# A change to a kernel

A Trainium2 kernel in raw Bass. Each change is traced through the code before it is run; then its result is given, and at the end why.

## The inputs

From the reference program:

~~~python
D_MODEL = 1024
BATCH = 1
SEQ = 256
DEPTH = 2
N_MIXERS = 2
N_ATTN_LAYERS = (DEPTH + 1) // 2
N_HGRN_LAYERS = DEPTH // 2
ATT_HEADS = 16
ATT_HEAD_DIM = 64
ATT_KV_HEADS = 2
Q_LORA_RANK = 256
IDX_HEADS = 8
IDX_DIM = 128
INDEX_TOPK = 256
Q_BLOCK = 128
ATT_KV_DIM = ATT_KV_HEADS * ATT_HEAD_DIM
ATT_IN_DIM = Q_LORA_RANK + 2 * ATT_KV_DIM + IDX_DIM + IDX_HEADS
HGRN_EXPAND = 128
HGRN_HEADS = D_MODEL // HGRN_EXPAND
HGRN_F_DIM = HGRN_HEADS * HGRN_EXPAND
HGRN_V_DIM = D_MODEL // HGRN_HEADS
HGRN_CHUNK = 64
HGRN_IN_DIM = 2 * HGRN_F_DIM + D_MODEL + D_MODEL
D_FF = -(-8 * D_MODEL // (3 * 256)) * 256
ROPE_THETA = 500000.0
ATT_ROT_DIM = ATT_HEAD_DIM // 4
IDX_ROT_DIM = IDX_DIM // 4
DEEPNORM_ALPHA = (2 * DEPTH) ** 0.25
DEEPNORM_BETA = (8 * DEPTH) ** -0.25
LN_EPS = 1e-5
RMS_EPS = 1e-6
DEPTH_2 = 1
CHUNK = 64
GLA_HEADS = 4
GLA_DK = 128
GLA_DV = 256
GLA_LOWRANK = 16
GLA_GATE_TEMP = 16.0
MLA_HEADS = 8
MLA_Q_LORA = 384
MLA_KV_LORA = 256
MLA_NOPE = 128
def setup_inputs(seed=0):
    out = dict(first_inputs(seed))
    for name, value in second_inputs(seed + 1).items():
        if name != "x":
            out[name + "_2"] = value
    return out
def setup_inputs(seed=0):
    import zlib
    import numpy as np
    out = dict(_drawn_inputs(seed))
    spreads = {}
    factors = {'att_g_cq': 7.5,
     'att_g_ik': 7.673,
     'att_b_ik': 8.0,
     'hgrn_g_norm': 7.647,
     'gla_norm_2': 27.536,
     'q_norm_2': 8.0,
     'kv_norm_2': 8.0,
     'b_gate_2': 8.0,
     'post_mix_norm_2': 3.307,
     'pre_ffn_norm_2': 3.423,
     'post_ffn_norm_2': 17.106,
     'b_a2_2': 3.976}
    for name, (base, spread) in spreads.items():
        noise = np.random.default_rng([zlib.crc32(name.encode()), seed]).standard_normal(out[name].shape)
        drawn = base * np.exp(spread * noise) if base else spread * noise
        out[name] = __import__('jax').numpy.asarray(drawn.astype(out[name].dtype))
    for name, factor in factors.items():
        out[name] = (out[name] * factor).astype(out[name].dtype)
    return out
~~~

## The kernel

This version passes the check below. Parts that the changes do not touch are left out, as marked.

~~~python
import math
import numpy as np
import concourse.bass as bass
from concourse import mybir
from contextlib import ExitStack
F32 = mybir.dt.float32
F32R = mybir.dt.float32r
BF16 = mybir.dt.bfloat16
I32 = mybir.dt.int32
ALU = mybir.AluOpType
ACT = mybir.ActivationFunctionType
AX = mybir.AxisListType
T = 256
D = 1024
P = 128
# ... lines 16 to 27 left out
CH = 64
NCH = T // CH
LEVELS = [128, 64, 32, 16, 8, 4, 2, 1]
MASKED = [0] + LEVELS[2:]
# ... lines 32 to 39 left out
SCRATCH, LINE = 8192, 512
# ... lines 41 to 44 left out
        self.sem, self.n, self.read = sem, 0, {}
    def up(self, k=1):
        self.n += k
        return k
    def now(self):
        return self.n
    def due(self, engine, k=1):
        self.read[id(engine)] = self.read.get(id(engine), 0) + k
        return self.read[id(engine)]
# ... lines 54 to 138 left out
def build(nc, A, out, marks):
    ctx = ExitStack()
    at = [SCRATCH + 128]
    with ctx:
        def sb(name, shape, dt=F32):
            at[0] = -(-(at[0] + math.prod(shape[1:]) * (2 if dt == BF16 else 4)) // 32) * 32
            return ctx.enter_context(nc.sbuf_tensor(name, shape, dt))
        def sem(name):
            return ctx.enter_context(nc.semaphore(name))
# ... lines 148 to 154 left out
        with nc.sbuf_tensor("stage", [P, RING, ROW], F32) as stage:
# ... lines 156 to 161 left out
        xh = sb("xh", [P, KD, T], F32R)
# ... lines 163 to 180 left out
        with nc.sbuf_tensor("arena", [P, ARENA], F32) as arena:
            pass
        with ExitStack() as placed:
            def inside(name, blocks, dt=F32R):
                return placed.enter_context(nc.sbuf_tensor(name, [P, blocks, T], dt))
            inside("below_oh", 24, F32)
            oh, ol, mixed_l, lat_h = inside("oh", KD), inside("ol", KD), inside("mixed_l", KD), inside("lat_h", 5)
            placed.enter_context(nc.sbuf_tensor("below_lat_l", [P, 18080 - 13568], F32))
# ... lines 189 to 191 left out
        def cut(at, *shape):
            n = math.prod(shape)
            assert at + n <= ARENA
            ap = arena[:, at:at + n]
            if len(shape) == 2:
                ap = ap.rearrange("p (a b) -> p a b", a=shape[0])
            if len(shape) == 3:
                ap = ap.rearrange("p (a b c) -> p a b c", a=shape[0], b=shape[1])
            if len(shape) == 4:
                ap = ap.rearrange("p (a b c d) -> p a b c d", a=shape[0], b=shape[1], c=shape[2])
            return ap
# ... lines 203 to 218 left out
        lg = [cut(at, 2, 3 * P) for at in (13216, 13984, 12288)]
# ... lines 220 to 222 left out
        causal = cut(17824, P)
        pos_i, pos_t = small[:, 126:128].bitcast(I32), trig_t[:, 0, :].bitcast(I32)
        ang24 = cut(12544, 2, 48)
        row_i, col_i, xor_i = (cut(13312 + j * CH, CH).bitcast(I32) for j in range(3))
        row_f, col_f, apart, far, ge = (*(cut(13504 + j * CH, CH) for j in range(4)), cut(13760, 6, CH))
        hv, hgate = cut(0, 2, D), cut(2048, 4, 2, T)
# ... lines 229 to 238 stand in the diff
        kdec, tk = cut(11264, GH, T), cut(12288, 2, NREST)
        gqh = cut(13728, 3, GH, T)
        z, nz = cut(11264, GH * T), cut(13728, GH * T)
        at_g = cut(16800, 2, 3 * P)
        ha, fl = sbias[0:GLR, 0:T], sbias[:, T:T + 24].rearrange("p (h f) -> p h f", h=GH)
        g_sq, g_rs, g_tmp = cut(9216, 2, T), cut(10240, 2, T), cut(10752, 512)
# ... lines 245 to 250 left out
        ps = ctx.enter_context(nc.psum_tensor("ps", [P, 8, 512], F32))
# ... lines 252 to 255 left out
        hi_done, lo_done, used = sem("hi_done"), sem("lo_done"), sem("used")
        act_step, dve_step, pool_step = Signal(sem("act_step")), Signal(sem("dve_step")), Signal(sem("pool_step"))
        def signals(names):
            return [Signal(sem(n)) for n in names.split()]
        consts, reduced, xt_ps, xt_done, xh_done, x_ready, nh_done, nx_ready = signals(
            "consts reduced xt_ps xt_done xh_done x_ready nh_done nx_ready")
        gains_in = sem("gains_in")
        y0_ps, y1_ps, var_ready, rs_ready, xn_ready, x2_ready, h2_ready = signals(
            "y0_ps y1_ps var_ready rs_ready xn_ready x2_ready h2_ready")
        gu_ps, tp_ps, hh_done, v0_ps = signals("gu_ps tp_ps hh_done v0_ps")
        numbers, trig_done, reduced_t, trig_t_done = signals("numbers trig_done reduced_t trig_t_done")
        first_hi, first_lo = signals("first_hi first_lo")
        QUARTER = TW // 4
        cqh_done, sq_done, ss_ps, rs_cq, iq_ps, iq_done, q_ps, q1_rot, q1_done, kr_done, kis_ready, k_rot = signals(
            "cqh_done sq_done ss_ps rs_cq iq_ps iq_done q_ps q1_rot q1_done kr_done kis_ready k_rot")
        kd_ps, kpad_done, scored = signals("kd_ps kpad_done scored")
        ki_var, ki_rstd, cq_ready, kd_ready, kt_ps, kt_ready = signals(
            "ki_var ki_rstd cq_ready kd_ready kt_ps kt_ready")
        iq_rot, iqt_ps, iqt_done, ix_ps, relu_done, q_copied, taken, best = signals(
            "iq_rot iqt_ps iqt_done ix_ps relu_done q_copied taken best")
        q_rot, qt_ps, qt_done, sel_done = signals("q_rot qt_ps qt_done sel_done")
        lg_ps, nmx_ready, p_ready, pn_ready, pt_ps, pts_done, ot_ps, oh_done = signals(
            "lg_ps nmx_ready p_ready pn_ready pt_ps pts_done ot_ps oh_done")
# ... lines 279 to 286 stand in the diff
            "ga_ps ga_at go_ps go_sq go_sum go_mean go_rs ya_done g_normed")
        lat_scaled, kx_done, lat_ps, lat_hi, lat_lo, krot_done, kn_ps, m_a, m_d = signals(
            "lat_scaled kx_done lat_ps lat_hi lat_lo krot_done kn_ps m_a m_d")
        ml_ps, ml_read, mx_done, mp_done, mr_done, mn_done, mt_ps, mt_done, mo_ps, oh_up, ol_up = signals(
            "ml_ps ml_read mx_done mp_done mr_done mn_done mt_ps mt_done mo_ps oh_up ol_up")
        FIRST = dict(marks)
        t_wo, t_ffn0, t_hi, t_hx, t_hwo, t_ffn1 = (FIRST[k] for k in ("wo", "ffn0", "hi", "hx", "hwo", "ffn1"))
        t_rest, t_gv, t_gq, t_gk, t_gg, t_gate, t_uq, t_ukv, t_gwo, t_mwo, t_out, t_ffn2 = (FIRST[k] for k in (
            "rest", "gv", "gq", "gk", "gg", "gate", "uq", "ukv", "gwo", "mwo", "out", "ffn2"))
        stationary = {0, *(t_hx + i for i, (x, j) in enumerate(HX) if x != "g"), *range(t_gq, t_ukv), *range(t_gwo, t_out),
                      *(base + f for base in (t_ffn0, t_ffn1, t_ffn2) for f in range(2 * BY_TOKEN, NF))}
# ... lines 298 to 303 left out
        def load(sp, n):
            if n >= RING:
                sp.wait_ge(used, n - RING + 1)
# ... lines 307 to 312 left out
        def hi(act, n):
            act.wait_ge(stage_in[ring(n)], come[n])
            part = (0, KD * IW if n == 1 else TW)
            nc.scalar.activation(tile_of(wh, n, *part), tile_of(stage, n, *part), ACT.Copy).then_inc(hi_done, 1)
        def lo(pool, n):
            pool.wait_ge(hi_done, n + 1)
            nc.gpsimd.tensor_tensor(tile_of(wl, n), tile_of(stage, n), tile_of(wh, n).bitcast(F32), ALU.subtract
            ).then_inc(lo_done, 1)
# ... lines 321 to 325 left out
        V = nc.vector
# ... lines 327 to 337 left out
        def tile_a(pe, n, b, kt=KD, width=256, m_cols=(0, 128), x0=0, done=True, fresh=None, src=None, only=None):
# ... lines 339 to 350 left out
            if done:
                last.then_inc(used, 1)
            return last
        def tile_b(pe, n, outs, kt=KD, width=256, cols=256, done=True, fresh=None):
# ... lines 355 to 363 left out
            if done:
                last.then_inc(used, 1)
# ... lines 366 to 376 left out
        def setup_pool(pool):
            nc.gpsimd.memset(ident[:], 0.0).then_inc(pool_step.sem, pool_step.up())
            pool.wait_ge(pool_step.sem, pool_step.now())
# ... lines 380 to 382 left out
            nc.gpsimd.memset(restart[:], 1.0).then_inc(pool_step.sem, pool_step.up())
            pool.wait_ge(pool_step.sem, pool_step.now())
            nc.gpsimd.memset(restart[:, 0:T:CH], 0.0)
            nc.gpsimd.memset(mbias[:], 0.0).then_inc(pool_step.sem, pool_step.up())
            pool.wait_ge(pool_step.sem, pool_step.now())
# ... lines 388 to 391 left out
            nc.gpsimd.memset(causal, 3.4e38).then_inc(pool_step.sem, pool_step.up())
            pool.wait_ge(pool_step.sem, pool_step.now())
# ... lines 394 to 396 left out
        def setup_pool2(pool):
            nc.gpsimd.iota(row_i, [[0, CH]], base=0, channel_multiplier=1)
            nc.gpsimd.iota(col_i, [[1, CH]], base=0, channel_multiplier=0).then_inc(numbers.sem, numbers.up())
# ... lines 400 to 416 left out
        def step(dve, ins):
            ins.then_inc(dve_step.sem, dve_step.up())
            dve.wait_ge(dve_step.sem, dve_step.now())
# ... lines 420 to 454 left out
        def setup_dve2(dve):
# ... lines 456 to 472 left out
            for x in (apart, row_f):
                V.tensor_scalar(far, x, float(CH), float(-CH), ALU.is_ge, ALU.mult).then_inc(dve_step.sem, dve_step.up())
                dve.wait_ge(dve_step.sem, dve_step.now())
                V.tensor_tensor(x, x, far, ALU.add).then_inc(dve_step.sem, dve_step.up())
# ... lines 477 to 491 left out
            V.tensor_tensor(top, lb_x[:, 0:8], lb_x[:, 8:16], ALU.add).then_inc(dve_step.sem, dve_step.up())
# ... lines 493 to 499 left out
            V.tensor_tensor(lb, lb_x[:, 0:8], lb_x[:, 8:16], ALU.add).then_inc(dve_step.sem, dve_step.up())
# ... lines 501 to 503 left out
            V.tensor_scalar(one_lb, lb, -1.0, 1.0, ALU.mult, ALU.add).then_inc(dve_step.sem, dve_step.up())
# ... lines 505 to 510 left out
        def setup_x_act(act):
# ... lines 512 to 514 left out
            for c in range(4):
                nc.scalar.activation(two(xh, c), two(x_raw, c), ACT.Copy).then_inc(xh_done.sem, xh_done.up())
# ... lines 517 to 524 left out
        def x_lo(dve, c, src):
            dve.wait_ge(xh_done.sem, xh_done.due(dve))
            V.tensor_tensor(two(xl, c), two(src, c), two(xh, c).bitcast(F32), ALU.subtract
            ).then_inc(x_ready.sem, x_ready.up())
        def rope(engine, step, done, scratch, x, cs, heads, half):
# ... lines 530 to 535 left out
            engine.tensor_tensor(m[3], lo_, sin, ALU.mult).then_inc(step.sem, step.up())
            engine.wait_ge(step.sem, step.now())
            engine.tensor_tensor(lo_, m[0], m[1], ALU.subtract)
            engine.tensor_tensor(up, m[2], m[3], ALU.add).then_inc(done.sem, done.up())
            engine.wait_ge(done.sem, done.now())
        def rope_ps(dve, done, x, cos, sin, half, to, m_ps, m_sb, scale=None):
# ... lines 542 to 551 left out
            V.tensor_tensor(to[..., half:2 * half], m_ps[1], m_sb[1], ALU.add).then_inc(done.sem, done.up())
# ... lines 553 to 563 left out
        def dsa_pe(pe):
            pe.wait_ge(consts.sem, consts.due(pe, 2))
            keep_warm(7, 12)
            for c in range(4):
                pe.wait_ge(first_lo.sem, c + 1)
                pe.wait_ge(x_ready.sem, x_ready.due(pe))
# ... lines 570 to 574 left out
            last.then_inc(used, 1)
# ... lines 576 to 582 left out
            last.then_inc(used, 1)
# ... lines 584 to 718 left out
        def attend_act(act, pairs, scale, outputs):
            def exps(i):
                act.wait_ge(nmx_ready.sem, nmx_ready.due(act))
                for e in range(2):
                    for t, (c0, c1) in enumerate(((0, P), (P, 3 * P))):
                        at = 8 + 8 * (i % 2) + 2 * e + t
# ... lines 725 to 741 left out
        def attend_dve(dve, pairs, scale, bias, outputs):
            def masked(i):
# ... lines 744 to 747 left out
                for e in range(2):
                    for t, (c0, c1) in enumerate(((0, P), (P, 3 * P))):
                        at = 12 + 8 * (i % 2) + 2 * e + t
# ... lines 751 to 753 left out
            def normalised(i):
                dve.wait_ge(p_ready.sem, p_ready.due(dve))
                at = 24 + 8 * (i % 2)
# ... lines 757 to 860 left out
        def dsa_dve(dve):
# ... lines 862 to 940 left out
            dve.wait_ge(used, 5)
# ... lines 942 to 950 left out
            mask = ps[:, 0, 0:3 * P]
# ... lines 952 to 957 left out
            def outputs(i):
                V.tensor_tensor(xl[:, i, :], ps[:, 6 + i % 2, 0:T], xh[:, i, :].bitcast(F32), ALU.subtract
                ).then_inc(x_ready.sem, x_ready.up())
            attend_dve(dve, HEADS // 2, HD ** -0.5, sbias[:], outputs)
        def dsa_pool(pool):
# ... lines 963 to 967 left out
            gp = nc.gpsimd
# ... lines 969 to 971 left out
            gp.tensor_tensor(m[3], lo_, sin, ALU.mult).then_inc(pool_step.sem, pool_step.up())
            pool.wait_ge(pool_step.sem, pool_step.now())
            gp.tensor_tensor(lo_, m[0], m[1], ALU.subtract)
            gp.tensor_tensor(up, m[2], m[3], ALU.add).then_inc(k_rot.sem, k_rot.up())
# ... lines 976 to 998 left out
        def flip_dve(dve, t, bank):
            for b in range(2):
# ... lines 1001 to 1003 left out
                ).then_inc(x_ready.sem, x_ready.up())
# ... lines 1005 to 1023 left out
        def layer_norm_dve(dve, t, bank, g, b_, gains, done):
# ... lines 1025 to 1036 left out
            for b in range(2):
                c = slice(b * 512, (b + 1) * 512)
                V.scalar_tensor_tensor(out=x_res[:, t, c], in0=ps[:, bank + b, :], scalar=root_of(t),
                                       in1=gain[b_][:, c], op0=ALU.mult, op1=ALU.add).then_inc(done.sem, done.up())
        def rms_add_dve(dve, t, bank, g, gains, done):
# ... lines 1042 to 1044 left out
            V.scalar_tensor_tensor(out=var_of(t), in0=mean_of(t), scalar=mean_of(t), in1=var_of(t),
                                   op0=ALU.mult, op1=ALU.add).then_inc(var_ready.sem, var_ready.up())
# ... lines 1047 to 1051 left out
            for b in range(2):
                x = x_res[:, t, b * 512:(b + 1) * 512]
                V.scalar_tensor_tensor(out=x, in0=ps[:, bank + b, :], scalar=root_of(t), in1=x,
                                       op0=ALU.mult, op1=ALU.add).then_inc(done.sem, done.up())
# ... lines 1056 to 1075 left out
        def arrived(dve, t, base):
            if t == 0:
                dve.wait_ge(y0_ps.sem, y0_ps.due(dve))
            else:
                dve.wait_ge(used, base)
# ... lines 1081 to 1085 left out
        def ffn_pe(pe, base, G, TP, flip, src=None, after=None):
# ... lines 1087 to 1096 left out
            def turn(p):
                pe.wait_ge(h_mul.sem, mul + 2 * p + 2)
                for f in range(2):
                    for t in range(2):
                        o = (2 * f + t) * P
                        last = nc.tensor.transpose(ps[:, TP + p, o:o + P], hp[:, p, t, f * P:(f + 1) * P], ident[:])
                last.then_inc(tp_ps.sem, tp_ps.up())
            def hidden(f):
# ... lines 1105 to 1112 left out
                last.then_inc(used, 1)
            for i in range(4):
                if i < 2:
                    pe.wait_ge(x_ready.sem, x_ready.due(pe))
# ... lines 1117 to 1126 left out
            for i in range(4):
                if i < 2:
                    pe.wait_ge(x_ready.sem, x_ready.due(pe))
                product(base + i, 1).then_inc(used, 1)
# ... lines 1131 to 1136 left out
            def down(j, t, halves=(0, 1)):
                pe.wait_ge(h_ready.sem, ready + j + 1)
                return rows_t(pe, base + NF + j, t, G + 2 - 2 * t, 2 * j, 2 * j, j == 0, j == PAIRS - 1, (hh, hl), halves)
            for j in range(PAIRS - 4):
# ... lines 1141 to 1145 left out
                down(j, 1).then_inc(used, 1)
# ... lines 1147 to 1149 left out
            for j in range(PAIRS - 4, PAIRS):
                if src is hs and j == PAIRS - 1:
                    down(j, 1, (0,))
                    flip_pe(pe, 0, G + 2, src)
                    down(j, 1, (1,)).then_inc(used, 1)
                elif src is None and j == PAIRS - 1:
                    down(j, 1, (0,)).then_inc(y1_ps.sem, y1_ps.up())
                    down(j, 1, (1,)).then_inc(used, 1)
                else:
                    down(j, 1).then_inc(used, 1)
# ... lines 1160 to 1163 left out
        def ffn_act(act, base, TP, G):
            nc.scalar.preload_act_table(ACT.Silu)
            mul = h_mul.seen(act)
            def turned_up(p):
                act.wait_ge(tp_ps.sem, tp_ps.due(act))
                nc.scalar.activation(hh[:, 2 * p:2 * p + 2, :], bank2(TP + p), ACT.Copy).then_inc(hh_done.sem, hh_done.up())
            def block_up(f):
                act.wait_ge(h_mul.sem, mul + f + 1)
                nc.scalar.activation(hh[:, f, :], slot(hp, f), ACT.Copy).then_inc(hh_done.sem, hh_done.up())
            for p in range(BY_TOKEN):
                n = base + 2 * p
                for t in range(2):
                    if t == 0:
                        act.wait_ge(gu_ps.sem, gu_ps.due(act))
                    else:
                        act.wait_ge(used, n + 2)
# ... lines 1180 to 1184 left out
            for f in range(2 * BY_TOKEN, NF):
                act.wait_ge(used, base + f + 1)
# ... lines 1187 to 1197 left out
        def ffn_dve(dve, base, TP, G):
# ... lines 1199 to 1203 left out
            def block_low(f):
                dve.wait_ge(hh_done.sem, hh_done.due(dve))
                ins = V.tensor_tensor(hl[:, f, :], slot(hp, f), hh[:, f, :].bitcast(F32), ALU.subtract)
# ... lines 1207 to 1220 left out
                ).then_inc(h_mul.sem, h_mul.up())
                if f == 2 * BY_TOKEN + 1:
                    turned_low(BY_TOKEN - 1)
                if f > 2 * BY_TOKEN:
                    block_low(f - 1)
            block_low(NF - 1)
# ... lines 1227 to 1235 stand in the diff
            for j in range(4):
                if j < 2:
                    pe.wait_ge(x_ready.sem, x_ready.due(pe))
                last = rows_t(pe, t_hi + j, 0, 4, 2 * j, 2 * j, j == 0, j == 3)
                if j == 2:
                    flip_pe(pe, 1, 0, x_res)
            last.then_inc(v0_ps.sem, v0_ps.up())
            for j in range(4):
                if j < 2:
                    pe.wait_ge(x_ready.sem, x_ready.due(pe))
                rows_t(pe, t_hi + j, 1, 6, 2 * j, 2 * j, j == 0, j == 3).then_inc(used, 1)
            def f_tile(j):
                if j:
                    pe.wait_ge(grown.sem, 7 * (j - 1) + 1)
                tile_a(pe, t_hx + HX.index(("f", j)), 0)
            def x_tile(n):
                kind, j = HX_X[n]
                if n >= 2:
                    pe.wait_ge(x_done.sem, n - 1)
                b = 1 + n % 2
                if kind == "q":
                    tile_a(pe, t_hx + HX.index((kind, j)), b)
# ... lines 1258 to 1266 stand in the diff
                def chunks(column, k_, q_):
                    for c in range(NCH):
# ... lines 1269 to 1275 stand in the diff
                for l in range(1, 6):
                    pe.wait_ge(grown.sem, 7 * j + l)
                    pe.wait_ge(carried.sem, 7 * j + l)
                    chunks(6 - l, ks[l], qs[l])
                pe.wait_ge(grown.sem, 7 * j + 6)
                pe.wait_ge(carried.sem, 7 * j + 6)
                pe.wait_ge(cross_ready.sem, h)
                for i in range(2):
                    c = 2 * i * CH
                    mm(ps[0:CH, 7, P + i * CH:P + (i + 1) * CH], ks[6][:, c:c + CH], qs[6][:, c + CH:c + 2 * CH], start=True, stop=True)
                pe.wait_ge(grown.sem, 7 * j + 7)
                pe.wait_ge(carried.sem, 7 * j + 7)
                mm(ps[:, 7, 0:P], ks[7][:, 0:P], qs[7][:, P:T], start=True, stop=True).then_inc(levels_ps.sem, levels_ps.up())
            def values(h):
                pe.wait_ge(at_ready.sem, h + 1)
                pe.wait_ge(cross_ready.sem, h + 1)
                j, e = h // 2, h % 2
                if e == 0:
                    pe.wait_ge(normed.sem, j)
                else:
                    pe.wait_ge(squared.sem, h)
                o_ = [ps[:, 6, e * T + t * P:e * T + (t + 1) * P] for t in range(2)]
                val = [hv[:, t, h * P:(h + 1) * P] for t in range(2)]
                mm(o_[0], at_h[:, e, 0, :], val[0], start=True, stop=True)
                mm(o_[1], at_h[:, e, 2, :], val[0], start=True, stop=False)
                mm(o_[1], at_h[:, e, 1, :], val[1], start=False, stop=True).then_inc(av_ps.sem, av_ps.up())
            def turn(j):
                pe.wait_ge(normed.sem, j + 1)
                for e in range(2):
                    for t in range(2):
                        last = nc.tensor.transpose(ps[:, TURNED[j], e * T + t * P:e * T + (t + 1) * P],
                                                   hgate[:, j, t, e * P:(e + 1) * P], ident[:])
                last.then_inc(xt_ps.sem, xt_ps.up())
            def out_rows(j, t, halves=(0, 1)):
                return rows_t(pe, t_hwo + j, t, 2 if t else 4, 2 * j, 2 * j, j == 0, j == 3, halves=halves)
# ... lines 1311 to 1314 left out
            for j in range(2):
                f_tile(j + 1)
                scores(2 * j)
                if j:
                    values(2 * j - 1)
                x_tile(2 * j + 3)
                scores(2 * j + 1)
                values(2 * j)
                x_tile(2 * j + 4)
            f_tile(3)
# ... lines 1325 to 1351 stand in the diff
                out_rows(j, 1).then_inc(used, 1)
                if j == 2:
                    flip_pe(pe, 0, 4, x_res)
        def grow(l, d):
            x = lev[:, l * LEV + d:l * LEV + d + 2 * (2 * T - d)]
# ... lines 1357 to 1360 left out
        def total(l):
            at = 2 * T - (2 * T >> (l - 1)) if l else 0
            return ps[:, 3 if l else 0, at:at + (2 * T >> l)]
        def hgrn_act(act):
# ... lines 1365 to 1367 left out
            def sigmoid(n, source, to, done):
                if n < t_hwo - 1:
                    hi_until(act, n + 4)
                act.wait_ge(used, n + 1)
# ... lines 1372 to 1384 left out
            def x_gate(n):
                sigmoid(t_hx + HX.index(HX_X[n]), ps[:, 1 + n % 2, :], sig[:, n % 2, :], x_sig)
            def carries(j):
                for l in range(1, 8):
                    d = 1 << (l - 1)
                    if l == 1:
                        act.wait_ge(based.sem, j + 1)
                    else:
                        act.wait_ge(grown.sem, 7 * j + l - 1)
                        act.wait_ge(carried.sem, carried.now())
                    nc.scalar.activation(carry(l, d), carry(l - 1, d), ACT.Copy).then_inc(carried.sem, carried.up())
            def crossing(h):
                act.wait_ge(levels_ps.sem, h + 1)
# ... lines 1398 to 1408 stand in the diff
                    at = h % 4 * 2 + t
                    ins = nc.scalar.activation(o_sq[:, h % 2 * 2 + t, :], ps[:, 6, h % 2 * T + t * P:h % 2 * T + (t + 1) * P],
                                               ACT.Square, accum_out=small[:, at:at + 1])
                ins.then_inc(squared.sem, squared.up())
            def roots(j):
                act.wait_ge(squared.sem, 2 * j + 2)
                at = j % 2 * 4
                nc.scalar.activation(small[:, 8 + at:12 + at], small[:, at:at + 4], ACT.Ln, scale=1.0 / P, bias=eps[:, 1:2]
                ).then_inc(act_step.sem, act_step.up())
                act.wait_ge(act_step.sem, act_step.now())
                nc.scalar.activation(small[:, 16 + at:20 + at], small[:, 8 + at:12 + at], ACT.Exp, scale=-0.5
                ).then_inc(hg_rs.sem, hg_rs.up())
            def uppers(j):
                act.wait_ge(xt_ps.sem, xt_ps.due(act))
                nc.scalar.activation(two(xh, j), bank2(TURNED[j]), ACT.Copy, scale=gt[:, 43:44]
                ).then_inc(xh_done.sem, xh_done.up())
            f_gate(0)
            x_gate(0)
            carries(0)
            x_gate(1)
            x_gate(2)
            for j in range(2):
                f_gate(j + 1)
                crossing(2 * j)
                if j:
                    squares(2 * j - 1)
                    roots(j - 1)
                x_gate(2 * j + 3)
                crossing(2 * j + 1)
                squares(2 * j)
                carries(j + 1)
                x_gate(2 * j + 4)
            f_gate(3)
            crossing(4)
# ... lines 1443 to 1466 stand in the diff
        def hgrn_dve(dve):
            V.memset(at_h, 0.0).then_inc(dve_step.sem, dve_step.up())
            for t in range(2):
                if t == 0:
                    dve.wait_ge(v0_ps.sem, v0_ps.due(dve))
                else:
                    dve.wait_ge(used, t_hi + 4)
                for c in range(2):
                    V.tensor_copy(hv[:, t, c * 512:(c + 1) * 512], ps[:, 4 + 2 * t + c, :]).then_inc(hg_v.sem, hg_v.up())
            def totals(j):
                dve.wait_ge(f_sig.sem, j + 1)
                if j > 0:
                    dve.wait_ge(at_ready.sem, min(2 * j - 1, 4))
                for l in range(6):
                    step(dve, V.tensor_reduce(total(l + 1), total(l).rearrange("p (n a) -> p n a", a=2), AX.X, ALU.mult))
            def x_product(n):
                kind, j = HX_X[n]
                dve.wait_ge(x_sig.sem, n + 1)
                to = hq[:, j % 3, :] if kind == "q" else hgate[:, j, :, :].rearrange("p t c -> p (t c)")
                V.tensor_tensor(to, ps[:, 1 + n % 2, :], sig[:, n % 2, :], ALU.mult).then_inc(x_done.sem, x_done.up())
            def growth(j):
                dve.wait_ge(levels_ps.sem, 2 * j)
                dve.wait_ge(x_done.sem, HX_X.index(("q", j)) + 1)
                V.tensor_scalar(lev[:, 2 * T:4 * T], ps[:, 0, :], -1.0, 1.0, ALU.mult, ALU.add)
                V.tensor_tensor(lev[:, 0:2 * T], hq[:, j % 3, :], ps[:, 0, :], ALU.mult).then_inc(based.sem, based.up())
                dve.wait_ge(based.sem, based.now())
                for l in range(1, 8):
                    d = 1 << (l - 1)
                    if l > 1:
                        dve.wait_ge(grown.sem, grown.now())
                        dve.wait_ge(carried.sem, 7 * j + l - 1)
                    n = 2 * T // (2 * d)
                    by = total(l - 1).rearrange("p (n a) -> p a n", a=2).unsqueeze(3).to_broadcast([P, 2, n, d])
# ... lines 1500 to 1520 stand in the diff
                for e in range(2):
                    for t in range(2):
                        x = hgate[:, j, t, e * P:(e + 1) * P]
                        at = 16 + j % 2 * 4 + 2 * e + t
                        ins = V.scalar_tensor_tensor(out=x, in0=ps[:, 6, e * T + t * P:e * T + (t + 1) * P],
                                                     scalar=small[:, at:at + 1], in1=x, op0=ALU.mult, op1=ALU.mult)
                ins.then_inc(normed.sem, normed.up())
            def lowers(j):
                dve.wait_ge(xh_done.sem, xh_done.due(dve))
                V.scalar_tensor_tensor(out=two(xl, j), in0=bank2(TURNED[j]), scalar=gt[:, 43:44], in1=two(xh, j).bitcast(F32),
                                       op0=ALU.mult, op1=ALU.subtract).then_inc(x_ready.sem, x_ready.up())
            totals(0)
            x_product(0)
            growth(0)
            x_product(1)
            x_product(2)
            for j in range(2):
                if j:
                    place(2 * j - 1)
                mask(2 * j)
                place(2 * j)
                totals(j + 1)
                if j:
                    norm(j - 1)
                x_product(2 * j + 3)
                growth(j + 1)
                mask(2 * j + 1)
                x_product(2 * j + 4)
# ... lines 1549 to 1570 stand in the diff
                root_act(act, t, which)
                if t:
                    hi_until(act, first + 8)
                if double:
                    pre_act(act, t, banks[t])
                if t == 0:
# ... lines 1577 to 1589 left out
        def gla_pe(pe, flip):
# ... lines 1591 to 1641 left out
            def scores(h):
                b = ps[:, 4 + h % 2, :]
                k_ = kdec[:, h, :]
                mm(b[0:CH, 0:T], k_[:, 0:CH], gqh[:, 0, h, :], start=True, stop=True)
                mm(b[CH:P, CH:T], k_[:, CH:P], gqh[:, 1, h, CH:T], start=True, stop=True)
                mm(b[0:CH, T:T + P], k_[:, P:P + CH], gqh[:, 2, h, P:T], start=True, stop=True)
                mm(b[CH:P, T + CH:T + P], k_[:, P + CH:T], gq[:, h, P + CH:T], start=True, stop=True).then_inc(ga_ps.sem, ga_ps.up())
            def values(h):
                pe.wait_ge(ga_at.sem, ga_at.due(pe))
                for j in range(2):
                    o_ = ps[:, 6 + h % 2, j * T:(j + 1) * T]
                    c = h * GV + j * P
                    mm(o_[:, 0:P], gv[:, 0, c:c + P], at_g[:, h % 2, 0:P], start=True, stop=True)
                    mm(o_[:, P:T], gv[:, 0, c:c + P], at_g[:, h % 2, P:T], start=True, stop=False)
                    last = mm(o_[:, P:T], gv[:, 1, c:c + P], at_g[:, h % 2, T:T + P], start=False, stop=True)
                last.then_inc(go_ps.sem, go_ps.up())
# ... lines 1658 to 1692 left out
        def gla_act(act):
            for o in range(GATES_AT):
# ... lines 1695 to 1707 left out
                act.wait_ge(used, n + 1)
# ... lines 1709 to 1713 left out
                elif j < 4:
                    nc.scalar.activation(gk[:, 2 * j - 4:2 * j - 2, :], b, ACT.Copy).then_inc(b2_a.sem, b2_a.up())
# ... lines 1716 to 1734 left out
            def gate(j):
                hi_until(act, t_gate + j + 4)
                act.wait_ge(used, t_gate + j + 1)
# ... lines 1738 to 1748 left out
            def squares(h):
                act.wait_ge(go_ps.sem, go_ps.due(act))
                nc.scalar.activation(g_sq[:, h % 2, :], ps[:, 6 + h % 2, 0:T], ACT.Square)
                nc.scalar.activation(ps[:, 3, T:2 * T], ps[:, 6 + h % 2, T:2 * T], ACT.Square
                ).then_inc(go_sq.sem, go_sq.up())
# ... lines 1754 to 1760 left out
            def uppers(h):
                act.wait_ge(xt_done.sem, xt_done.due(act))
                nc.scalar.activation(two(xh, h), two(sg, h), ACT.Copy).then_inc(nh_done.sem, nh_done.up())
# ... lines 1764 to 1778 left out
        def turned(dve, done, m, x1, x2, cos, sin, to):
# ... lines 1780 to 1784 left out
            for e in range(2):
                for x, (y, by, op) in enumerate(((x1, m1, ALU.subtract), (x2, m2, ALU.add))):
                    a = slice((2 * e + x) * HR, (2 * e + x + 1) * HR)
                    ins = V.tensor_tensor(to[a], y[a], by[a], op)
            ins.then_inc(done.sem, done.up())
        def gla_dve(dve):
            for o in range(B2_D):
                dve.wait_ge(used, t_rest + o + 1)
# ... lines 1793 to 1821 left out
            for m in range(5):
                ins = V.scalar_tensor_tensor(out=lat_l[:, m, :], in0=ps[:, 4 + m // 2, m % 2 * T:(m % 2 + 1) * T],
# ... lines 1824 to 1853 left out
            def weights(h):
                dve.wait_ge(ga_ps.sem, ga_ps.due(dve))
                b, x = ps[:, 4 + h % 2, :], at_g[:, h % 2, :]
                V.tensor_copy(x[0:CH, :], b[0:CH, 0:3 * P]).then_inc(dve_step.sem, dve_step.up())
                V.tensor_copy(x[CH:P, CH:T], b[CH:P, CH:T]).then_inc(dve_step.sem, dve_step.up())
                V.tensor_copy(x[CH:P, T + CH:T + P], b[CH:P, T + CH:T + P]).then_inc(ga_at.sem, ga_at.up())
            weights(0)
            for h in range(GH):
# ... lines 1862 to 1871 left out
                for j in range(2):
                    ins = V.scalar_tensor_tensor(out=sg[:, 2 * h + j, :], in0=y[:, j, :], scalar=gt[:, 36 + j:37 + j],
# ... lines 1874 to 1876 left out
        def mla_pe(pe):
# ... lines 1878 to 1930 left out
            def values(i):
                pe.wait_ge(mt_done.sem, i + 1)
                if i >= 2:
                    pe.wait_ge(ol_up.sem, i - 1)
                else:
                    pe.wait_ge(m_d.sem, 3)
                for e in range(2):
                    h = 2 * i + e
                    pt = ptm[:, i % 2, e, :]
                    o_ = ps[:, 6 + i % 2, e * T:(e + 1) * T]
                    val = [vm[:, t, h * MV:(h + 1) * MV] for t in range(2)]
                    mm(o_[:, 0:P], val[0], pt[:, 0:P], start=True, stop=True)
                    mm(o_[:, P:T], val[0], pt[:, P:2 * P], start=True, stop=False)
                    last = mm(o_[:, P:T], val[1], pt[:, 2 * P:3 * P], start=False, stop=True)
                last.then_inc(mo_ps.sem, mo_ps.up())
# ... lines 1946 to 1973 left out
            for j in range(4):
                pe.wait_ge(x_ready.sem, x_ready.due(pe))
                last = rows_t(pe, t_out + j, 0, 0, 2 * j, 2 * j, j == 0, j == 3, (hh, mixed_l))
            last.then_inc(y0_ps.sem, y0_ps.up())
            for j in range(3):
                rows_t(pe, t_out + j, 1, 2, 2 * j, 2 * j, j == 0, False, (hh, mixed_l)).then_inc(used, 1)
# ... lines 1980 to 1982 left out
            rows_t(pe, t_out + j, 1, 2, 2 * j, 2 * j, False, True, (hh, mixed_l), (1,)).then_inc(used, 1)
        def mla_act(act):
            def latent_copy(to, n, b, made=None):
                if made is None:
                    act.wait_ge(used, n + 1)
# ... lines 1988 to 1998 left out
            def exps(i):
                at = 8 + 12 * i
# ... lines 2001 to 2011 left out
            def weights_turned(i):
                act.wait_ge(mt_ps.sem, i + 1)
                nc.scalar.activation(ptm[:, i % 2, :, :], ps[:, 4:6, 0:3 * P], ACT.Copy).then_inc(mt_done.sem, mt_done.up())
            def uppers(i):
                act.wait_ge(mo_ps.sem, i + 1)
                nc.scalar.activation(two(oh, i), bank2(6 + i % 2), ACT.Copy).then_inc(oh_up.sem, oh_up.up())
# ... lines 2018 to 2048 left out
            for c in range(4):
                act.wait_ge(xt_done.sem, xt_done.due(act))
                nc.scalar.activation(two(hh, c), bank2(4 + c), ACT.Copy).then_inc(xh_done.sem, xh_done.up())
                if c:
                    hi_until(act, t_out + min(1 + c, 3))
        def mla_dve(dve):
            dve.wait_ge(used, t_uq + 1)
# ... lines 2056 to 2061 left out
            for h in range(MH):
                j, a = h // 4, slice(h % 4 * HR, (h % 4 + 1) * HR)
                for x, (y, op) in enumerate(((x1, ALU.subtract), (x2, ALU.add))):
                    to = (2 * (h % 2) + x) * HR
                    ins = V.tensor_tensor(rr[to:to + HR, h // 2, :], y[a, j, :], rs[a, x, j, :], op)
            ins.then_inc(m_d.sem, m_d.up())
            for j, vb in enumerate((4, 6)):
                dve.wait_ge(used, t_ukv + j + 1)
# ... lines 2070 to 2072 left out
            def masked(i):
# ... lines 2074 to 2080 left out
                at = 8 + 12 * i
                mx = small[:, at:at + 4].rearrange("p (e t) -> p e t", e=2)
                V.tensor_reduce(mx[:, :, 0], x[:, :, 0:P], AX.X, ALU.max)
                V.tensor_reduce(mx[:, :, 1], x[:, :, P:3 * P], AX.X, ALU.max).then_inc(mx_done.sem, mx_done.up())
            def shares(i):
                dve.wait_ge(mp_done.sem, i + 1)
                at = 16 + 12 * i
                V.reciprocal(small[:, at:at + 4], small[:, at:at + 4]).then_inc(mr_done.sem, mr_done.up())
            def lowers(i):
                dve.wait_ge(oh_up.sem, i + 1)
                V.tensor_tensor(two(ol, i), bank2(6 + i % 2), two(oh, i).bitcast(F32), ALU.subtract
                ).then_inc(ol_up.sem, ol_up.up())
            def gated(c):
                dve.wait_ge(used, t_gwo + c + 1)
# ... lines 2095 to 2114 left out
            for c in range(5):
                if c < 4:
                    dve.wait_ge(used, t_mwo + c + 1)
# ... lines 2118 to 2122 left out
                if c:
                    dve.wait_ge(xh_done.sem, xh_done.due(dve))
                    V.tensor_tensor(two(mixed_l, c - 1), bank2(3 + c), two(hh, c - 1).bitcast(F32),
                                    ALU.subtract).then_inc(x_ready.sem, x_ready.up())
# ... lines 2127 to 2134 left out
        def finish_dve(dve):
# ... lines 2136 to 2145 left out
            dve.wait_ge(used, len(tiles))
            moments(1)
            step(dve, V.bn_aggr(stat[:, 28:30], stat[:, 12:24]))
            V.scalar_tensor_tensor(out=var_of(1), in0=mean_of(1), scalar=mean_of(1), in1=var_of(1),
                                   op0=ALU.mult, op1=ALU.add).then_inc(var_ready.sem, var_ready.up())
# ... lines 2151 to 2153 left out
            for b in range(2):
                x = x_res[:, 1, b * 512:(b + 1) * 512]
                V.scalar_tensor_tensor(out=x, in0=ps[:, 4 + b, :], scalar=root_of(1), in1=x,
                                       op0=ALU.mult, op1=ALU.add).then_inc(x2_ready.sem, x2_ready.up())
# ... lines 2158 to 2204 left out
        def _(pool):
            setup_pool(pool)
            for n in range(2, 7):
                lo(pool, n)
            dsa_pool(pool)
            lo(pool, 7)
            def until(n, m):
                for i in range(n, m):
                    lo(pool, i)
            lo(pool, 8)
            pool.wait_ge(pn_ready.sem, HEADS // 2)
# ... lines 2216 to 2222 stand in the diff
                ).then_inc(nx_ready.sem, nx_ready.up())
            until(t_uq + 4, len(tiles))
        @block.vector
        def _(dve):
            setup_dve(dve)
            dsa_dve(dve)
            dve.wait_ge(x_in, 16)
            layer_norms_dve(dve, t_ffn0, (4, 6), 0, 2)
            ffn_dve(dve, t_ffn0, 4, 0)
# ... lines 2232 to 2273 left out
~~~

## The check

Each version is built for the chip and then run in the instruction-level simulator with its race detector on. The run must end, and the outputs must be finite and agree with the reference within bounds. A version can fail by a data race, a semaphore race, a deadlock, NaN or inf, wrong values, a read of memory that it has not written, or a refusal by the build. The simulator fills memory that was never written with NaN and refuses most reads of bytes that still belong to an earlier tile. The race detector takes semaphore waits and drains, with what follows from them, as order. Queue order serves between TensorE's matmuls and transposes, except in the row-tile case below; on another engine it does not order a compute instruction's write after an earlier compute instruction's read, whatever the distance. It also counts as data races, when nothing orders them, two engines on one PSUM bank and 32-partition quadrant, reads included; two matmuls from different row tiles of one tiling mode into one bank and quadrant; and two Pool instructions in which different Q7 cores both read or both write the same 16 partitions, the cores being counted from each operand's start partition. A wait on an engine's compute instruction covers its earlier compute instructions. Most reads of SBUF or PSUM bytes last written under another tensor's name are refused, padding included.

## Change 1, to the kernel above

~~~diff
--- before.py
+++ after.py
@@ -229,10 +229,9 @@
         LEV = 2 * 2 * T
         lev = cut(4096, 8 * LEV + T)
         hq, sig = cut(12544, 3, 2 * T), cut(14080, 2, 2 * T)
-        masked_a = cut(15360, 2, len(MASKED) * CH)
+        masked_a = [cut(at, 2, len(MASKED) * CH) for at in (15360, 17536)]
         at_h = cut(16256, 2, 3, P)
         o_sq = cut(17024, 4, P)
-        evens = [cut(15104, T), cut(17536, P)]
         lb, one_lb, lb_x = small[:, 84:92], small[:, 92:100], small[:, 100:124]
         gates, sg, gv = cut(0, 16, T), cut(4096, KD, T), cut(6144, 2, D)
         gq, gk, gb = cut(8192, GH, T), cut(9216, GH, T), cut(10240, GH, T)
@@ -279,8 +278,8 @@
         s_done, h_mul, h_ready = signals("s_done h_mul h_ready")
         lb_in, lb_exp, hg_v, f_sig, x_sig, x_done, squared, hg_rs, normed = signals(
             "lb_in lb_exp hg_v f_sig x_sig x_done squared hg_rs normed")
-        based, grown, carried, levels_ps, cross_ready, masked_ready, at_summed, at_ready, av_ps = signals(
-            "based grown carried levels_ps cross_ready masked_ready at_summed at_ready av_ps")
+        based, grown, carried, levels_ps, cross_ready, masked_ready, at_ready, av_ps = signals(
+            "based grown carried levels_ps cross_ready masked_ready at_ready av_ps")
         b2_d, b2_a, ha_ps, ha_done, z_ps, z_done, nz_done, sp_done, gb_done, kdec_e, gqh_done, gates_done = signals(
             "b2_d b2_a ha_ps ha_done z_ps z_done nz_done sp_done gb_done kdec_e gqh_done gates_done")
         ga_ps, ga_at, go_ps, go_sq, go_sum, go_mean, go_rs, ya_done, g_normed = signals(
@@ -1227,9 +1226,9 @@
             tp_ps.skip(dve, BY_TOKEN)
         def flat(x):
             return x.rearrange("p a b -> p (a b)")
-        TURNED = (2, 2, 0, 1)
+        TURNED = (1, 3, 2, 0)
         def level_bank(h):
-            return 0 if h >= 6 else 4
+            return 0 if h == 7 else 4
         def at_c():
             return ps[:, 3, 0:2 * CH].rearrange("p (i t) -> p i t", i=2)
         def hgrn_pe(pe):
@@ -1258,9 +1257,10 @@
                 else:
                     tile_b(pe, t_hx + HX.index((kind, j)), [(t, 0, ps[:, b, t * T:(t + 1) * T]) for t in range(2)])
             def scores(h):
-                if h == 6:
-                    pe.wait_ge(grown.sem, 22)
-                    pe.wait_ge(x_done.sem, 7)
+                if h == 7:
+                    pe.wait_ge(x_ready.sem, x_ready.due(pe))
+                else:
+                    pe.wait_ge(masked_ready.sem, h)
                 j, e = h // 2, h % 2
                 qs = [lev[:, l * LEV + e * T:l * LEV + (e + 1) * T] for l in range(8)]
                 ks = [lev[:, l * LEV + (2 + e) * T:l * LEV + (3 + e) * T] for l in range(8)]
@@ -1269,7 +1269,6 @@
                         t = slice(c * CH, (c + 1) * CH)
                         mm(ps[c % 2 * CH:(c % 2 + 1) * CH, level_bank(h) + c // 2, column * CH:(column + 1) * CH],
                            k_[:, t], q_[:, t], start=True, stop=True)
-                pe.wait_ge(masked_ready.sem, h - 1 if h == 6 else h)
                 pe.wait_ge(based.sem, j + 1)
                 chunks(0, ks[0], hq[:, j % 3, e * T:(e + 1) * T])
                 chunks(6, ks[0], qs[0])
@@ -1325,27 +1324,28 @@
             scores(4)
             values(3)
             scores(5)
+            pe.wait_ge(x_done.sem, 7)
+            turn(0)
+            values(4)
             x_tile(7)
+            values(5)
             scores(6)
-            values(4)
+            turn(1)
+            scores(7)
+            pe.wait_ge(masked_ready.sem, 7)
+            out_rows(0, 0)
+            values(6)
             pe.wait_ge(x_done.sem, 8)
-            turn(0)
-            values(5)
-            scores(7)
-            pe.wait_ge(masked_ready.sem, 6)
-            pe.wait_ge(x_ready.sem, x_ready.due(pe))
-            out_rows(0, 0, (0,))
-            values(6)
-            turn(1)
-            out_rows(0, 0, (1,))
-            values(7)
+            turn(2)
             pe.wait_ge(x_ready.sem, x_ready.due(pe))
             out_rows(1, 0, (0,))
-            turn(2)
+            values(7)
             out_rows(1, 0, (1,))
+            pe.wait_ge(x_ready.sem, x_ready.due(pe))
+            out_rows(2, 0, (0,))
+            pe.wait_ge(masked_ready.sem, 8)
             turn(3)
-            pe.wait_ge(x_ready.sem, x_ready.due(pe))
-            out_rows(2, 0)
+            out_rows(2, 0, (1,))
             pe.wait_ge(x_ready.sem, x_ready.due(pe))
             out_rows(3, 0).then_inc(y0_ps.sem, y0_ps.up())
             for j in range(4):
@@ -1398,11 +1398,6 @@
                 nc.scalar.activation(at_h[:, h % 2, 2, :], ps[:, 7, 0:P], ACT.Copy)
                 nc.scalar.activation(at_h[0:CH, h % 2, 0:2, CH:P], ps[0:CH, 7, P:2 * P].rearrange("p (i t) -> p i t", i=2),
                                      ACT.Copy).then_inc(cross_ready.sem, cross_ready.up())
-            def placed(h):
-                act.wait_ge(at_summed.sem, h - 3)
-                nc.scalar.activation(at_h[0:CH, h % 2, 0:2, 0:CH], at_c()[0:CH, :, :], ACT.Copy)
-                nc.scalar.activation(at_h[CH:P, h % 2, 0:2, CH:P], at_c()[CH:P, :, :], ACT.Copy
-                ).then_inc(at_ready.sem, at_ready.up())
             def squares(h):
                 act.wait_ge(av_ps.sem, h + 1)
                 for t in range(2):
@@ -1443,24 +1438,20 @@
             squares(3)
             roots(1)
             crossing(5)
+            uppers(0)
+            squares(4)
             carries(3)
-            x_gate(7)
-            placed(4)
-            squares(4)
-            crossing(6)
-            uppers(0)
-            placed(5)
             squares(5)
             roots(2)
-            placed(6)
+            crossing(6)
+            uppers(1)
+            x_gate(7)
             crossing(7)
             hi_until(act, t_hwo + 3)
             squares(6)
-            uppers(1)
-            placed(7)
+            uppers(2)
             squares(7)
             roots(3)
-            uppers(2)
             uppers(3)
             load_gain(act, 0, A["ln_g"][1, 0, :])
             load_gain(act, 1, A["ln_b"][1, 0, :])
@@ -1500,21 +1491,17 @@
                     V.tensor_tensor(grow(l, d), grow(l - 1, d), by, ALU.mult).then_inc(grown.sem, grown.up())
             def mask(h):
                 dve.wait_ge(levels_ps.sem, h + 1)
+                if h >= 6:
+                    dve.wait_ge(at_ready.sem, h - 1)
                 b = level_bank(h)
-                V.tensor_tensor(masked_a, ps[:, b:b + 2, 0:len(MASKED) * CH],
+                V.tensor_tensor(masked_a[h % 2], ps[:, b:b + 2, 0:len(MASKED) * CH],
                                 lmask[:, :, :].rearrange("p l t -> p (l t)").unsqueeze(1).to_broadcast(
                                     [P, 2, len(MASKED) * CH]), ALU.mult).then_inc(masked_ready.sem, masked_ready.up())
             def place(h):
                 dve.wait_ge(masked_ready.sem, h + 1)
-                step(dve, V.tensor_reduce(at_c(), masked_a.rearrange("p i (l t) -> p i t l", t=CH), AX.X, ALU.add))
+                step(dve, V.tensor_reduce(at_c(), masked_a[h % 2].rearrange("p i (l t) -> p i t l", t=CH), AX.X, ALU.add))
                 V.tensor_copy(at_h[0:CH, h % 2, 0:2, 0:CH], at_c()[0:CH, :, :])
                 V.tensor_copy(at_h[CH:P, h % 2, 0:2, CH:P], at_c()[CH:P, :, :]).then_inc(at_ready.sem, at_ready.up())
-            def summed(h):
-                dve.wait_ge(masked_ready.sem, h + 1)
-                dve.wait_ge(at_ready.sem, h)
-                V.tensor_reduce(at_c(), masked_a.rearrange("p i (l t) -> p i t l", t=CH), AX.X, ALU.add
-                ).then_inc(at_summed.sem, at_summed.up())
-                dve.wait_ge(at_summed.sem, at_summed.now())
             def norm(j):
                 dve.wait_ge(hg_rs.sem, j + 1)
                 dve.wait_ge(x_done.sem, HX_X.index(("g", j)) + 1)
@@ -1549,22 +1536,34 @@
             place(3)
             mask(4)
             totals(3)
+            norm(1)
+            mask(5)
+            lowers(0)
             growth(3)
-            norm(1)
-            summed(4)
-            x_product(7)
-            mask(5)
-            summed(5)
             mask(6)
-            lowers(0)
-            summed(6)
             norm(2)
             mask(7)
-            summed(7)
             lowers(1)
+            x_product(7)
+            lowers(2)
             norm(3)
-            lowers(2)
             lowers(3)
+        def level_sums_pool(pool, h):
+            pool.wait_ge(masked_ready.sem, h + 1)
+            x = masked_a[h % 2].rearrange("p i (l t) -> p i l t", t=CH)
+            gp = nc.gpsimd
+            gp.tensor_tensor(x[:, :, 0:3, :], x[:, :, 0:3, :], x[:, :, 3:6, :], ALU.add).then_inc(pool_step.sem, pool_step.up())
+            pool.wait_ge(pool_step.sem, pool_step.now())
+            gp.tensor_tensor(x[:, :, 0, :], x[:, :, 0, :], x[:, :, 1, :], ALU.add)
+            gp.tensor_tensor(x[:, :, 2, :], x[:, :, 2, :], x[:, :, 6, :], ALU.add).then_inc(pool_step.sem, pool_step.up())
+            pool.wait_ge(pool_step.sem, pool_step.now())
+            up, down = slice(0, CH), slice(CH, P)
+            gp.tensor_tensor(at_h[up, h % 2, 0:2, up], x[up, :, 0, :], x[up, :, 2, :], ALU.add
+            ).then_inc(pool_step.sem, pool_step.up())
+            pool.wait_ge(pool_step.sem, pool_step.now())
+            gp.tensor_tensor(at_h[down, h % 2, 0:2, down], x[down, :, 0, :], x[down, :, 2, :], ALU.add
+            ).then_inc(at_ready.sem, at_ready.up())
+            pool.wait_ge(at_ready.sem, h + 1)
         def boundary_act(act, first, banks, which, double=False):
             for t in range(2):
                 hi_until(act, first + 5 + 2 * t)
@@ -2216,7 +2215,12 @@
             until(9, t_ffn0 + 12)
             pool.wait_ge(xn_ready.sem, 4)
             setup_pool2(pool)
-            until(t_ffn0 + 12, t_uq + 4)
+            until(t_ffn0 + 12, t_hwo + 2)
+            level_sums_pool(pool, 4)
+            lo(pool, t_hwo + 2)
+            for h in range(5, 8):
+                level_sums_pool(pool, h)
+            until(t_hwo + 3, t_uq + 4)
             for c in range(4):
                 pool.wait_ge(nh_done.sem, nh_done.due(pool))
                 nc.gpsimd.tensor_tensor(two(xl, c), two(sg, c), two(xh, c).bitcast(F32), ALU.subtract
~~~

### Trace

1. Hunks in order.
 - `masked_a` becomes two buffers, at 15360 and 17536; `evens` goes.
 - `at_summed` goes.
 - `TURNED` becomes (1, 3, 2, 0); `level_bank` is 0 only for h = 7.
 - `scores` waits: h = 7 on `x_ready`, the others on `masked_ready` h.
 - The PE tail is reordered: `turn(0)` and `values(4)` now stand before `x_tile(7)`.
 - ACT: `placed` removed; `uppers(0)` now comes before `squares(4)` and `x_gate(7)`.
 - DVE: `summed` removed; `mask` for h >= 6 waits on `at_ready`; the tail is reordered, with `x_product(7)` late.
 - New `level_sums_pool` for h = 4..7.
 - The Pool queue puts these sums around `lo(pool, t_hwo + 2)`.

2. Space. `MASKED` has 7 entries, so one buffer is 2*7*64 = 896 words. The first ends at 16256, where `at_h` starts; `at_h` ends at 17024 and `o_sq` at 17536. The second buffer is 17536..18432. It covers `causal` (17824), which `setup_pool` writes at the start. The placed tensors run past this, because `below_lat_l` ends at 18080 and `lat_l` has five blocks of 256 after it. The limit ARENA itself is on a left-out line; nothing printed contradicts the fit.

3. Are the Pool sums arithmetically right and ordered? Levels 0..2 take 3..5, then 0 takes 1 and 2 takes 6, then 0 + 2 is written: all seven levels. The two unwaited adds touch disjoint levels on the same cores. The `down` add starts at partition 64, so its cores differ from those of a full-height add; the Trainium skill states that consecutive Pool instructions are not a barrier between Q7 cores. A `pool_step` wait stands before it and an `at_ready` wait after it, so both sides are ordered. All operands are in SBUF, which suits an engine without PSUM access.

4. Can a sum overwrite `at_h` while `values(h-2)` reads it? For h = 4 the Pool waits on `masked_ready` 5, after `levels_ps` 5, and `values(2)` precedes `scores(4)` on PE. For h = 6, `values(4)` precedes `scores(6)`. The chain closes it. `crossing(6)` and `crossing(7)` come after `squares(4)` and `squares(5)`, which wait for `av_ps`.

5. Is a `masked_a` slot rewritten early? `mask(6)` waits `at_ready` 5, the sum of h = 4; `mask(7)` waits 6. `mask(5)` follows `place(3)`, whose reduction is stepped. Ordered.

6. Banks. `turn(0)` writes bank 1 after `x_done` 7, so `x_product(6)` has read it. `turn(1)` writes bank 3 after `scores(6)`, which waits `grown` 28, so the reads of `total` in growth(3) are over. `scores(7)` writes banks 0 and 1 after the first `x_ready`, that is `lowers(0)`. `turn(2)` writes bank 2 after `x_done` 8. `turn(3)` writes bank 0 after `masked_ready` 8. `out_rows(0, 0)` writes banks 4 and 5 after `masked_ready` 7. No collision appears. The four PE waits on `x_ready` match the four `lowers`.

7. Moving `turn(0)` ahead of `x_tile(7)` also moves its consumers. Who still reads `xh`? The old tail had `x_tile(7)`, then `pe.wait_ge(x_done.sem, 8)`, then `turn(0)`: the last projection from the layer input had finished before `xt_ps` could rise. The new tail waits only for `x_done` 7 (x_product(6)), runs `turn(0)` with `last.then_inc(xt_ps.sem, ...)`, then `values(4)`, then `x_tile(7)`.

8. What does `uppers(0)` write? `nc.scalar.activation(two(xh, j), bank2(TURNED[j]), ACT.Copy, ...)`, thus the first pair of blocks of `xh`, after `act.wait_ge(xt_ps.sem, xt_ps.due(act))`. `lowers(0)` then writes `two(xl, j)` and raises `x_ready`. On ACT, `uppers(0)` follows `crossing(5)`, which needs `levels_ps` 6, available before `turn(0)`. So ACT may write as soon as `turn(0)` ends.

9. What does `x_tile(7)` read? Its g branch is `tile_b(pe, t_hx + HX.index((kind, j)), [...])`. `tile_b` has no source parameter; its body is left out. The layer input comes to PE as `xh` and `xl` through `x_ready`: the `t_hi` rows use the default source, and calls for another source pass it explicitly, as `(hh, hl)` and `(hh, mixed_l)` show. The same default source serves `out_rows`, whose operands are exactly what `uppers` and `lowers` write. So the projection tiles read all of `xh` and `xl`, blocks 0 and 1 included, with KD = 8 contraction blocks.

10. Does a wait order this pair? `x_tile(7)` waits only `x_done` 6. `values(4)` before it waits `at_ready` 5, `cross_ready` 5 and `normed` 2; none comes from `uppers(0)`: `crossing(4)` and roots(1) precede it on ACT, and `norm(1)` precedes `lowers(0)` on DVE. In the other direction `uppers(0)` waits for `xt_ps` 1, raised before `x_tile(7)`, and `lowers(0)` for `xh_done` alone. Neither side waits on the other, so the read of `xh` and the ACT write are unordered, and likewise `xl` with the DVE write. If the write lands first, the last gate projection also uses turned hidden values in place of the layer input.

11. Could program flow stop before that? `lo(pool, t_hwo + 2)` stands before `level_sums_pool(5)` and needs `hi(t_hwo + 2)`. The sigmoid of the f3 tile calls `hi_until(act, n + 4)` with n = t_hwo - 2; whether this includes tile t_hwo + 2 is on a left-out line. If it does not, the later `hi_until(act, t_hwo + 3)` sits behind `squares(5)`, which needs that very sum, and the queues stop. This is possible only. It would bite at `values(5)`, after `x_tile(7)` on PE.

12. `norm(2)` now precedes `x_product(7)`. `growth(3)` needs q3 by index 6, and g in order puts g3 last, so g2 is expected by index 6; the list itself is left out.

13. Weighing. The unordered pair on `xh`/`xl` exists on every schedule, and its accesses come before the point of the possible stop. The forecast is a data race between `uppers(0)`/`lowers(0)` and `x_tile(7)`.

Verdict before the run: it fails with a data race (chance of passing: 9 in 100).

### Result

The version failed with a data race.

~~~text
RaceCondition: Single-core race (core 0)
READ(xh) without proper synchronization with prior op WRITE(xh) which is Activation instruction #306, but this READ is only synchronized with Activation instructions through #303.
Prior Instruction I-991 : ACT Activation wait:S[xt_ps]>=9 out=[dt.float32r@xh_set:[[2048, 128], [1, 512]]] in=[dt.float32@ps_set+512:[[4096, 128], [1, 512]], 0, dt.float32@cst_set+43:[[327, 128], [1, 1]], 0] func=ActivationFunctionType.Copy  update:S[xh_done]++1
Current Instruction I-6495 :  PE Matmult wait:S[lo_done]>=56 out=[dt.float32@ps_set+1024:[[4096, 128], [1, 256]]] in=[dt.float32r@wh_set+6576:[[13056, 128], [1, 256]], dt.float32r@xh_set:[[2048, 128], [1, 128]]] start_tensor_calc=True stop_tensor_calc=False tile_size=(128, 128) tile_position=(0, 0) 
~~~

## Trying a fix

Steps 7 to 10 found it. PE I-6495, writing bank 2 (`ps_set+1024`), is `x_tile(7)` reading `xh`; ACT I-991, on bank 1 (`ps_set+512`), is `uppers(0)`, #306, while PE knows only #303. The read must precede `turn(0)`, whose `xt_ps` increment releases both writers.

~~~diff
--- before.py
+++ after.py
@@ -1325,8 +1325,8 @@
             values(3)
             scores(5)
+            x_tile(7)
             pe.wait_ge(x_done.sem, 7)
             turn(0)
             values(4)
-            x_tile(7)
             values(5)
             scores(6)
~~~

`xt_ps` now rises after the last projection, so `uppers(0)` follows its reads of `xh`, and `lowers(0)`, through `xh_done`, those of `xl`. Bank 2 is free at `x_done` 6 and stays untouched until `turn(2)` after `x_done` 8. No count changes. The remaining risk is step 11: if `hi_until` excludes its bound, `lo(pool, t_hwo + 2)` stops the queues before `level_sums_pool(pool, 5)`. The bounds ending at plus 3 make inclusion likely. Chance of passing: 72 in 100.

The patched version passed the check.

The pass confirms that the `xh` race is gone and that step 11's stop does not occur with this Pool order; nothing was run on a chip. The patch cures the fault and gives up `turn(0)` and `values(4)` ahead of `x_tile(7)`. "The read must precede `turn(0)`" is too strong: an ACT wait on `used` before `uppers(0)` could serve. Bank 2 is not "untouched": `x_tile(7)` writes it, then `x_gate(7)` and `x_product(7)` read it. Inclusion in `hi_until` was guessed from left-out lines.

## Why change 1 failed

Before one engine overwrites an operand that another engine reads, one of its waits must be satisfied only after the last read of the old contents. The Trainium skill's architecture page says engines synchronise only through semaphores, so on a chip too the overwrite could come before the read. Before the change, PE issued `x_tile(7)` and then `pe.wait_ge(x_done.sem, 8)` ahead of `turn(0)`, and the place of `x_tile(7)` before `turn(0)` protected both `xh` and `xl`.

The trace in hindsight. The forecast was right, and steps 8 to 10 decided it. Step 10 says "`x_tile(7)` waits only `x_done` 6"; the message shows its matmul also waiting for `lo_done` at 56, which still brings no order past ACT #303. Step 7 says the new tail "waits only for `x_done` 7"; `turn(0)` itself also waits `normed` 1. Step 10 gives the wait of `uppers(0)` as `xt_ps` 1; the message shows `xt_ps` at 9, the running count of `due`, which leaves the argument as it was.

Step 9 rested on the left-out body of `tile_b`; the message confirms its read of `xh` from offset 0. The `xl` half is not named by the message. Steps 2, 11 and 12 rested on left-out lines. The patched version keeps the Pool order of step 11, the `norm(2)` order of step 12 and the layout of step 2, so none of those doubts fails in the simulator.

To carry over. When a step that releases an in-place overwrite on another engine is moved earlier, list every later read of the old contents and find the wait that holds the overwrite behind the last of them.
